# A change to a kernel

A Trainium2 kernel in raw Bass. Each change is traced through the code before it is run; then its result is given, and at the end why.

## The inputs

From the reference program:

~~~python
D_MODEL = 1024
BATCH = 1
SEQ = 128
DEPTH = 2
DEC_BATCH = 1
DEC_SEQ = 512
PAST_LEN = 128
GRID_W = 64
HEAD_DIM = 64
MLA_HEADS = 6
MLA_Q_LORA = 256
MLA_KV_LORA = 128
MLA_NOPE = 64
MLA_ROPE = 32
MLA_V = 64
NA_HEADS = 4
NA_WIN_ROWS = 8
NA_WIN_COLS = 16
GQA_HEADS = 6
GQA_KV_HEADS = 2
MIX_W = MLA_HEADS * MLA_V + NA_HEADS * HEAD_DIM + GQA_HEADS * HEAD_DIM
D_FF = -(-8 * D_MODEL // (3 * 256)) * 256
ROPE_THETA = 10000.0
Q_BLOCK = 128
EPS = 1e-6
NEG_INF = -1e30
OFF_CKV = MLA_Q_LORA
OFF_KROPE = OFF_CKV + MLA_KV_LORA
OFF_NA = OFF_KROPE + MLA_ROPE
OFF_GQA = OFF_NA + 3 * NA_HEADS * HEAD_DIM
OFF_GK = OFF_GQA + GQA_HEADS * HEAD_DIM
OFF_GV = OFF_GK + GQA_KV_HEADS * HEAD_DIM
IN_COLS = OFF_GV + GQA_KV_HEADS * HEAD_DIM
kernel_name = 'hybrid_mla_natten_gqa_diffusion_step'
~~~

The reference program's inputs, by name, type and shape:

~~~text
x_prompt: float32 [1, 128, 1024]
x_sample: float32 [1, 512, 1024]
cache_mla_ckv: float32 [1, 2, 128, 128]
cache_mla_krope: float32 [1, 2, 128, 32]
cache_na_k: float32 [1, 2, 128, 4, 64]
cache_na_v: float32 [1, 2, 128, 4, 64]
cache_gqa_k: float32 [1, 2, 128, 2, 64]
cache_gqa_v: float32 [1, 2, 128, 2, 64]
c: float32 [1, 1024]
c_ctx: float32 [1024]
w_ada: float32 [2, 1024, 6144]
b_ada: float32 [2, 6144]
norm_mix_g: float32 [2, 1024]
norm_ffn_g: float32 [2, 1024]
w_in: float32 [2, 1024, 1824]
mla_q_norm_g: float32 [2, 256]
mla_kv_norm_g: float32 [2, 128]
w_q_up: float32 [2, 256, 576]
w_kv_up: float32 [2, 128, 768]
na_rpb: float32 [2, 4, 15, 31]
gqa_q_norm_g: float32 [2, 64]
gqa_k_norm_g: float32 [2, 64]
w_out: float32 [2, 1024, 1024]
w_gate: float32 [2, 1024, 2816]
w_up: float32 [2, 1024, 2816]
w_down: float32 [2, 2816, 1024]
final_norm_g: float32 [1024]
~~~

## The kernel

This version passes the check below. Parts that the changes do not touch are left out, as marked.

~~~python
from contextlib import ExitStack
import concourse.bass as bass
from concourse import mybir
F32 = mybir.dt.float32
F32R = mybir.dt.float32r
ALU = mybir.AluOpType
ACT = mybir.ActivationFunctionType
AX = mybir.AxisListType
P = 128
DM = 1024
KD = DM // P
LAT, CTX, T = 512, 128, 640
HALF = T // 2
NT = T // P
DEPTH = 2
EPS = 1e-6
GRID_W, ROWS = 64, 8
OFF_CKV, OFF_KR, OFF_NA = 256, 384, 416
# ... lines 19 to 21 left out
G_V = OFF_G + 512
IN_COLS = G_V + 128
IC = 8
ICW = IN_COLS // IC
QW = 576
FF = 2816
# ... lines 28 to 35 stand in the diff
HD_SCALE = 0.125
HEADS = [("na", h) for h in range(4)] + [("mla", h) for h in range(6)] + [("gqa", h) for h in range(6)]
PAIR_TILE = [3, 4, 0, 1, 2, 5, 6, 7]
NH = len(HEADS)
NP = NH // 2
UNITS = 5 * NH
# ... lines 42 to 101 left out
MISC_AT = {s: n for n, s in enumerate(MISC)}
# ... lines 103 to 109 stand in the diff
def v_at(pair):
    return pair if pair < 2 else pair - 3
def last_t_of(g):
    return T_AT[("T", g, 4)]
def build(nc, a, out):
    ctx = ExitStack()
    with ctx:
        def sem(name):
            return ctx.enter_context(nc.semaphore(name))
# ... lines 119 to 130 stand in the diff
        qn_g = sb("qn_g", [P, DEPTH, 2])
# ... lines 132 to 137 left out
        stat = sb("stat", [P, NT, 10])
# ... lines 139 to 146 left out
        rinv = sb("rinv", [P, UNITS])
# ... lines 148 to 153 left out
        s1.close()
        hT = sb("hT", [P, KD, 2, T], F32R)
        s2 = ExitStack()
# ... lines 157 to 163 stand in the diff
        sl = sb("sl", [P, 2, HALF], F32, s3)
        mm = sb("mm", [P, 2, HALF], F32, s3)
        wo_raw = sb("wo_raw", [P, 2, KD, P], F32, s3)
        wo = sb("wo", [P, 2, 2, KD, P], F32R, s3)
        dw_raw = sb("dw_raw", [P, 2, DM], F32, s3)
        s3.close()
        z = sb("z", [P, NT, IN_COLS])
        qm = sb("qm", [P, NT, QW])
        sb("z_end", [P, 32])
# ... lines 173 to 178 stand in the diff
        s4.close()
        s5 = ExitStack()
        gw_raw = sb("gw_raw", [P, 2, KD, 256], F32, s5)
        gw = sb("gw", [P, 2, 2, KD, 256], F32R, s5)
        dw = sb("dw", [P, 2, 2, DM], F32R, s5)
        s5.close()
        V = sb("V", [P, 2, 2, 6, 192], F32R)
        K = sb("K", [P, 2, 2, KEYS], F32R)
        Q = sb("Q", [P, 2, 2, T], F32R)
# ... lines 188 to 193 stand in the diff
        const_in = sem("const_in")
# ... lines 195 to 204 stand in the diff
        ss_done = sem("ss_done")
# ... lines 206 to 212 left out
        wi_in = [sem(f"wi_in{i}") for i in range(2)]
        wi_hi = sem("wi_hi")
# ... lines 215 to 221 stand in the diff
        cstat = sem("cstat")
        cstat_ms = sem("cstat_ms")
# ... lines 224 to 248 left out
        max_ready = sem("max_ready")
# ... lines 250 to 255 stand in the diff
        pv_done = sem("pv_done")
# ... lines 257 to 271 left out
        mm_ready = sem("mm_ready")
# ... lines 273 to 278 stand in the diff
        passed_pe = sem("passed_pe")
        passed_sc = sem("passed_sc")
        passed_po = sem("passed_po")
        y_out = sem("y_out")
        XD = KD + FB * KD
        def settled(eng, passed):
            eng.sem_inc(passed, 1)
# ... lines 286 to 289 left out
        def v_sources(g, q):
            kind, h = HEADS[g]
            pair = g // 2
            res = []
            for slot in range(2):
                c0 = NA_V + 64 * (h + slot) if kind == "na" else G_V + 64 * ((h + slot) // 3)
                cc = 64 * (h + slot) if kind == "na" else 64 * ((h + slot) // 3)
                cache = vc_na if kind == "na" else vc_g
                d0 = 128 * slot
# ... lines 299 to 322 stand in the diff
            elif kind == "na":
                t = probs[:, g % 2, i, 0:(NA_M[i][1] - NA_M[i][0] + 2) * P]
# ... lines 325 to 352 stand in the diff
                    sp.dma_start(kc_na[64 * r:64 * r + 64], a["na_kT"][l]).then_inc(small_in, 16)
                    sp.dma_start(kc_g[64 * r:64 * r + 64], a["g_kT"][l]).then_inc(small_in, 16)
                sp.dma_start(kc_mla[:], a["ckvT"][l]).then_inc(small_in, 16)
# ... lines 356 to 370 stand in the diff
                    sp.dma_start(out[name][l], z[:, tile, c0:c0 + w]).then_inc(kv_out, 16)
# ... lines 372 to 379 stand in the diff
                sp.wait_ge(misc_done, l * NM + NM)
# ... lines 381 to 406 left out
        def _(pe):
            def split_mm(dst, lh, ll, rh, rl, start, stop):
# ... lines 409 to 421 stand in the diff
                    m = pe.matmul(ps[:, j, 0:HALF], ones[:], sq[:, k % 2, j * HALF:(j + 1) * HALF],
                                  start=k == 0, stop=k == KD - 1, skip_group_check=True)
                m.then_inc(ss_done, 1)
            prev7 = [None]
            def take7(l):
                done, per_layer, n = prev7[0]
                pe.wait_ge(done, l * per_layer + n)
            def misc_step(l, what, g):
# ... lines 430 to 466 left out
                else:
                    tiles = [0, 1, 2, 3] if what == "Va" else [4, 5]
                    for n, t in enumerate(tiles):
                        k0 = {4: 640, 5: LAT}.get(t, t * P)
                        src = [wkv[:, q, h * P:(h + 2) * P].rearrange("p (a b) -> p a b", a=2)[:, :, 64:P] for q in range(2)]
                        m = split_mm(ps[:, 7, n * P:(n + 1) * P], ckvT[:, 0, k0:k0 + P], ckvT[:, 1, k0:k0 + P],
# ... lines 473 to 489 stand in the diff
                        n = c * NT + t
                        if c == 0 and t == 0:
                            for k in range(KD):
                                pe.wait_ge(h_ready, l * 2 * KD + k + 1)
                                m = split_mm(ps[:, 0, 0:ICW], hT[:, k, 0, 0:P], hT[:, k, 1, 0:P],
# ... lines 495 to 497 left out
                        if n >= 6:
                            pe.wait_ge(z_done, l * IC * NT + n - 5)
                        for k in range(KD):
                            m = split_mm(ps[:, n % 6, 0:ICW], hT[:, k, 0, t * P:(t + 1) * P], hT[:, k, 1, t * P:(t + 1) * P],
# ... lines 502 to 508 stand in the diff
                    for t in range(4):
# ... lines 510 to 532 left out
                for s in SCHED:
                    if s[0] == "S":
                        _, g, i = s
# ... lines 536 to 551 left out
                        for n, (bank, c0, w, k0) in enumerate(parts):
                            dst = ps[:, bank, c0:c0 + w]
                            first = c0 == 0
                            if kind == "mla":
                                m = split_mm(dst, Q[0:96, gb, 0, qs], Q[0:96, gb, 1, qs], K[0:96, gb, 0, k0:k0 + w],
                                             K[0:96, gb, 1, k0:k0 + w], first, True)
                            else:
                                pe.matmul(dst, Q[:, gb, 0, qs], K[:, gb, 0, k0:k0 + w], start=first, stop=False,
                                          skip_group_check=True)
# ... lines 561 to 574 stand in the diff
                        for i in range(a0, a1 + 1):
# ... lines 576 to 583 left out
                        def pv(g=g, mt=mt, n=n, a0=a0, a1=a1):
                            pair, slot = g // 2, g % 2
                            if slot == 0 and mt == 0:
                                if kind_of_pair(pair) == "mla":
                                    pe.wait_ge(misc_done, l * NM + MISC_AT[("Vb", 2 * pair)] + 1)
                                else:
                                    pe.wait_ge(v_ready, l * NV + v_at(pair) + 1)
                                if pair > 0:
                                    pe.wait_ge(o_ready, l * NP + pair)
# ... lines 593 to 596 left out
                            m = split_mm(ps[:, 6, cols], lh, ll, pT[:, n % 2, 0, cols], pT[:, n % 2, 1, cols],
                                         slot == 0 and mt == 0, False)
                            m.then_inc(pv_done, 1)
                        pending.append(pv)
# ... lines 601 to 607 stand in the diff
                        m.then_inc(pT_ps, 1)
                        flush()
                        def pvp(pair=pair, n=n):
# ... lines 611 to 625 left out
                for o in range(KD):
# ... lines 627 to 634 stand in the diff
                            m = split_mm(ps[:, 2 + 2 * (o % 3) + j, 0:HALF], wo[:, o % 2, 0, k, :], wo[:, o % 2, 1, k, :],
# ... lines 636 to 684 left out
        def _(sc):
# ... lines 686 to 712 left out
            def misc_hi_part(l, what, g):
# ... lines 714 to 735 left out
                else:
                    pair = g // 2
                    if what == "Va" and pair >= 2:
                        sc.wait_ge(pv_done, l * TS + T_AT[("TP", pair - 2)] + 1)
                    t0, n = (0, 4) if what == "Va" else (4, 2)
                    dst = v_slots(pair, 0, t0, n)
                    i = sc.activation(dst, ps[:, 7, 0:n * P].rearrange("p (t a b) -> p t a b", t=n, a=2), ACT.Copy)
                i.then_inc(misc_hi, 1)
            def exponentials(l, u):
# ... lines 745 to 747 left out
                sc.wait_ge(max_ready, l * UNITS + u + 1)
                if i == 0 and g >= 2:
                    sc.wait_ge(pT_ps, l * TS + last_t_of(g - 2) + 1)
                if i == 4:
                    if g >= 2:
                        sc.wait_ge(pT_ps, l * TS + T_AT[("TP", g // 2 - 1)] + 1)
                    src, dst = ps[:, bk, 0:P], probs_p[:, g % 2, :]
                elif kind == "na":
                    w = (NA_M[i][1] - NA_M[i][0] + 2) * P
                    src, dst = ps[:, bk, 0:w], probs[:, g % 2, i, 0:w]
                else:
# ... lines 759 to 772 stand in the diff
                    if c >= 2:
# ... lines 774 to 779 stand in the diff
                    for t in range(NT):
# ... lines 781 to 797 stand in the diff
                        sc.activation(stat[:, :, 0:2], stat[:, :, 0:2], ACT.Sqrt).then_inc(cstat_rms, 1)
                sc.wait_ge(z_done, l * IC * NT + IC * NT)
# ... lines 800 to 802 left out
                for e in range(4):
# ... lines 804 to 807 left out
                    if e < 2:
                        sc.activation(cqT[:, e, 0, 0:LAT], ps[:, e, :], ACT.Copy, scale=qn_g[:, l, e:e + 1]).then_inc(cT_hi, 1)
                    elif e == 2:
                        sc.activation(ckvT[:, 0, 0:LAT], ps[:, e, :], ACT.Copy).then_inc(cT_hi, 1)
# ... lines 812 to 823 left out
                for s in SCHED:
# ... lines 825 to 827 left out
                    elif s[0] in ("T", "TP"):
# ... lines 829 to 837 left out
                        sc.activation(pT[:, n % 2, 0, c0:c1], ps[:, 4 + n % 2, c0:c1], ACT.Copy).then_inc(pT_hi, 1)
                    elif s[0] == "OUT":
                        pair = s[1]
                        o = PAIR_TILE[pair]
                        sc.wait_ge(pv_done, l * TS + T_AT[("TP", pair)] + 1)
                        sc.activation(hT[:, o, 0, 0:LAT], ps[:, 6, :], ACT.Copy)
                        sc.activation(hT[:, o, 0, LAT:T], ps[:, 7, 0:P], ACT.Copy).then_inc(o_hi, 1)
                    elif s[0] == "C":
                        cached_keys(l, s[1])
# ... lines 847 to 852 stand in the diff
# ... lines 853 to 855 left out
                        sc.activation(ztmp[:], z[:, t, OFF_G:G_V], ACT.Square).then_inc(gsq, 1)
                    elif s[0] == "GR":
                        sc.wait_ge(cstat_ms, 2 * l + 2)
                        sc.activation(stat[:, :, 2:10], stat[:, :, 2:10], ACT.Sqrt).then_inc(cstat_rms, 1)
                    elif s[0] == "V":
                        g = s[1]
                        pair = g // 2
                        if pair >= 2:
                            sc.wait_ge(pv_done, l * TS + T_AT[("TP", pair - 2)] + 1)
# ... lines 865 to 884 left out
                def ffn_block(b, last):
# ... lines 886 to 889 left out
                    for j in range(2):
# ... lines 891 to 893 left out
                        for hf_ in range(2):
                            sc.wait_ge(mm_ready, base + 2 * j + hf_ + 1)
                            sc.activation(act[:, j, 0, hf_ * HALF:(hf_ + 1) * HALF], mm[:, hf_], ACT.Copy).then_inc(act_hi, 1)
# ... lines 897 to 903 left out
            for k in range(KD):
                if k >= 2:
                    sc.wait_ge(ss_done, DEPTH * 2 * KD + k - 1)
                sc.activation(sq[:, k % 2], x[:, k], ACT.Square).then_inc(sq_ready, 1)
            rms(DEPTH * 2 + 1)
        @block.vector
        def _(ve):
            def f(t):
                return t.bitcast(F32)
# ... lines 913 to 923 stand in the diff
            def mean_square(n, ss):
                ve.wait_ge(ss_done, ss)
                ve.tensor_scalar(rstd[:].rearrange("p (a b) -> p a b", a=2), ps[:, 0:2, 0:HALF], 1.0 / DM, EPS,
                                 ALU.mult, ALU.add).then_inc(ms_ready, 1)
                ve.wait_ge(rms_ready, n)
                ve.reciprocal(rstd[:], rstd[:]).then_inc(rstd_ready, 1)
            def modulated(l, nrm):
                base = l * 2 * KD + nrm * KD
                for k in range(KD):
                    ve.wait_ge(tn_ready, base + k + 1)
                    if k == 0:
                        ve.wait_ge(coef_done, 2 * l + nrm + 1)
# ... lines 936 to 952 left out
            def cached_keys(l, g):
                kind, h = HEADS[g]
                gb = g % 2
                if kind == "na":
                    n, src, r = g, kc_na[0:64, h, :], slice(0, 64)
                elif kind == "gqa":
                    n, src, r = g - 4, kc_g[0:64, h // 3, :], slice(0, 64)
                elif h < 2:
                    n, src, r = g, kc_pe[64:96, :], slice(64, 96)
# ... lines 962 to 967 left out
            def misc_lo_part(l, what, g):
# ... lines 969 to 971 left out
                if what in ("Qa", "Qb"):
                    c0, c1 = (0, LAT) if what == "Qa" else (LAT, T)
                    if kind == "mla":
                        r, dst, scale = slice(0, 96), Q[0:96, gb, 1, c0:c1], MLA_SCALE
                    else:
                        r, dst, scale = slice(0, 64), Q[64:P, gb, 0, c0:c1], HD_SCALE
# ... lines 978 to 990 left out
                else:
                    pair = g // 2
                    t0, n = (0, 4) if what == "Va" else (4, 2)
# ... lines 994 to 1007 stand in the diff
                    lo(wi[:, c % 2, 1], wi_raw[:, c % 2], wi[:, c % 2, 0]).then_inc(wi_ready, 1)
                wi_split(0)
                wi_split(1)
# ... lines 1011 to 1019 stand in the diff
                ve.wait_ge(cstat_rms, 2 * l + 1)
                ve.reciprocal(stat[:, :, 0:2], stat[:, :, 0:2]).then_inc(cstat, 1)
                ve.wait_ge(cstat, 2 * l + 1)
                ve.wait_ge(small_in, (l + 1) * 160)
                for t in range(NT):
                    ve.tensor_scalar(z[:, t, 0:256], z[:, t, 0:256], stat[:, t, 0:1], None, ALU.mult)
                    ve.scalar_tensor_tensor(out=z[:, t, OFF_CKV:OFF_KR], in0=z[:, t, OFF_CKV:OFF_KR],
                                            scalar=stat[:, t, 1:2], in1=kv_g[:], op0=ALU.mult, op1=ALU.mult).then_inc(c_norm, 1)
                cached_keys(l, 0)
                misc_lo_part(l, "Ka", 0)
                for e in range(4):
                    if e == 2:
                        misc_lo_part(l, "Qa", 0)
                    ve.wait_ge(cT_hi, l * 4 + e + 1)
                    if e < 2:
                        ve.scalar_tensor_tensor(out=cqT[:, e, 1, 0:LAT], in0=ps[:, e, :], scalar=qn_g[:, l, e:e + 1],
                                                in1=f(cqT[:, e, 0, 0:LAT]), op0=ALU.mult, op1=ALU.subtract).then_inc(cT_ready, 1)
# ... lines 1037 to 1047 left out
                for s in SCHED:
                    if s[0] == "S":
                        _, g, i = s
                        kind = HEADS[g][0]
# ... lines 1052 to 1061 stand in the diff
                            w = (NA_M[i][1] - NA_M[i][0] + 1) * P
                            if i == 0:
                                ve.wait_ge(bias_ready, l * 4 + g + 1)
                            ve.tensor_tensor(ps[:, bk, 0:w], ps[:, bk, 0:w], bias_h[:, g % 2, NA_OFF[i]:NA_OFF[i] + w],
                                             ALU.add).then_inc(biased, 1)
                            ve.wait_ge(biased, l * 16 + 4 * g + i + 1)
                            src = ps[:, bk, 0:w + P]
                        else:
                            src = ps[:, bk:bk + 2, 0:HALF]
# ... lines 1071 to 1082 left out
                    elif s[0] == "OUT":
                        pair = s[1]
# ... lines 1085 to 1164 left out
        def _(po):
            def rotate(own, n, d, view, cos, sin, tmp):
# ... lines 1167 to 1170 left out
                for b in range(2):
                    po.tensor_tensor(t4[:, :, :, b, :], halves[:, :, :, 1 - b, :],
                                     s4[:, :, b, :].unsqueeze(1).broadcast_to([P, n, 2, w]), ALU.mult).then_inc(pool_own, 1)
                po.wait_ge(pool_own, own + 2)
                po.tensor_tensor(view, view, cos.unsqueeze(1).broadcast_to([P, n, d]), ALU.mult).then_inc(pool_own, 1)
                po.wait_ge(pool_own, own + 3)
                return po.tensor_tensor(view, view, tmp, ALU.add)
            OWN = 3 * 12
            po.memset(ones[:], 1.0).then_inc(ones_set, 1)
            def modulated(base, n):
                po.wait_ge(rstd_ready, n)
                for k in range(KD):
                    if k >= 2:
                        po.wait_ge(h_ready, base + k - 1)
                    po.tensor_tensor(tn[:, k % 2], x[:, k], rstd[:], ALU.mult).then_inc(tn_ready, 1)
            def window(l, h):
# ... lines 1187 to 1194 stand in the diff
                settled(po, passed_po)
                zeros = V[:, 0, 0, 0, 64:P].bitcast(F32)
                po.memset(bass.AP(tensor=zeros.tensor, offset=zeros.offset, ap=[list(zeros.ap[0]), [192, 24], [1, 64]]),
                          0.0).then_inc(vz_done, 1)
                turned = 0
                for s in SCHED:
                    if s[0] == "BM":
                        h = s[1]
                        po.wait_ge(win_in, 16 * (4 * l + h + 1))
                        if h >= 2:
                            po.wait_ge(max_ready, l * UNITS + 5 * (h - 1))
                        for n in range(4):
# ... lines 1207 to 1210 left out
                            src = bass.AP(tensor=w.tensor, offset=w.offset + WIN - 1 - 15 * kc0,
# ... lines 1212 to 1220 left out
                    elif s[0] in ("KR", "QR"):
                        t = s[1]
                        if t == 0 and s[0] == "KR":
                            po.wait_ge(kv_out, l * 64 + 64)
                        if t == 0 and s[0] == "QR":
                            po.wait_ge(qm_done, l * 2 * NT + 2 * NT)
                        if turned:
                            po.wait_ge(q_roped, l * 8 + turned)
# ... lines 1229 to 1232 left out
                        tmp = rstd[:, 0:32 * n].rearrange("p (h d) -> p h d", h=n)
                        rotate(l * OWN + 3 * turned, n, 32, view, rope[:, t, 0, 64:96], rope[:, t, 1, 64:96],
                               tmp).then_inc(q_roped, 1)
# ... lines 1236 to 1242 stand in the diff
                        view = z[:, t, OFF_G:G_V].rearrange("p (h d) -> p h d", h=8)
                        tmp = ztmp[:].rearrange("p (h d) -> p h d", h=8)
                        if t:
                            po.wait_ge(g_roped, l * 4 + t)
                        rotate(l * OWN + 24 + 3 * t, 8, 64, view, rope[:, t, 0, 0:64], rope[:, t, 1, 0:64], tmp).then_inc(g_roped, 1)
                        po.wait_ge(g_roped, l * 4 + t + 1)
                po.wait_ge(coef_done, 2 * l + 2)
# ... lines 1250 to 1272 left out
    return rope, mask, np.eye(P, dtype=np.float32)
def kernel(**inputs):
# ... lines 1275 to 1280 left out
    xs = g["x_sample"][0].reshape(ROWS, GRID_W, DM).transpose(1, 0, 2).reshape(LAT, DM)
    rpb = np.pad(g["na_rpb"].transpose(0, 1, 3, 2), ((0, 0), (0, 0), (16, 16), (0, 0)))
    rpb = rpb.reshape(DEPTH, 4, 63 * 15)[:, :, ::-1]
# ... lines 1284 to 1290 stand in the diff
        "qn_g": feat(g["mla_q_norm_g"]).transpose(2, 0, 1),
        "kv_g": g["mla_kv_norm_g"],
        "g8": np.concatenate([np.tile(g["gqa_q_norm_g"], (1, 6)), np.tile(g["gqa_k_norm_g"], (1, 2))], 1),
# ... lines 1294 to 1297 left out
        "g_kT": g["cache_gqa_k"][0].transpose(0, 3, 2, 1),
# ... lines 1299 to 1305 stand in the diff
            "o_nav": (DEPTH, P, 256), "o_gk": (DEPTH, P, P), "o_gv": (DEPTH, P, P)}
    nc = bacc.Bacc("TRN2", target_bir_lowering=False, num_devices=1)
    arrays = {k: np.ascontiguousarray(v) for k, v in arrays.items()}
# ... lines 1309 to 1318 left out
~~~

## The check

Each version is built for the chip and then run in the instruction-level simulator with its race detector on. The run must end, and the outputs must be finite and agree with the reference within bounds. A version can fail by a data race, a semaphore race, a deadlock, NaN or inf, wrong values, a read of memory that it has not written, or a refusal by the build. The simulator fills memory that was never written with NaN and refuses most reads of bytes that still belong to an earlier tile.

## Change 1, to the kernel above

~~~diff
--- before.py
+++ after.py
@@ -28,8 +28,15 @@
 FB = FF // 256
 NADA = 48
 ADA1 = 16
-ADA_RING = 2
-ADA_RING1 = 10
+POOL_ADA1 = [2, 5, 8, 11, 14]
+POOL_ADA2 = [t for t in range(ADA1, NADA) if (t - ADA1) % 16 % 2 and (t - ADA1) % 16 < 15]
+DVE_ADA1 = [t for t in range(ADA1) if t not in POOL_ADA1]
+DVE_ADA2 = [t for t in range(ADA1, NADA) if t not in POOL_ADA2]
+DVE_RING1, DVE_RING2, POOL_RING = 7, 2, 2
+PSUMS = 2 * (len(POOL_ADA1) + len(POOL_ADA2))
+NDVE = NADA - PSUMS // 2
+DVE_GROUP = 3
+POOL_GROUP = 2
 KEYS = 768
 WIN = 713
 MLA_SCALE = 96.0 ** -0.5
@@ -103,7 +110,6 @@
 NM = len(MISC)
 T_AT = {s: n for n, s in enumerate([s for s in SCHED if s[0] in ("T", "TP")])}
 S_AT = {s: n for n, s in enumerate([s for s in SCHED if s[0] == "S"])}
-ADA_AT = {2 * n: t for n, t in enumerate(range(ADA1, NADA))}
 NV = 5
 def kind_of_pair(pair):
     return HEADS[2 * pair][0]
@@ -119,12 +125,10 @@
         def sb(name, shape, dt=F32, scope=ctx):
             return scope.enter_context(nc.sbuf_tensor(name, shape, dt))
         x = sb("x", [P, KD, T])
-        ada_w = sb("ada_w", [P, ADA_RING, KD, P])
+        ada_w = sb("ada_w", [P, DVE_RING2, DM])
         mod = sb("mod", [P, NADA, 2])
         coef = sb("coef", [P, 2, KD, 2])
         rstd = sb("rstd", [P, T])
-        cond = sb("cond", [P, KD, 2])
-        silu_c = sb("silu_c", [P, KD, 2])
         b_ada = sb("b_ada", [P, DEPTH, NADA])
         norm_g = sb("norm_g", [P, DEPTH, 2, KD])
         fin_g = sb("fin_g", [P, KD])
@@ -157,7 +161,9 @@
         sq = sb("sq", [P, 2, T], F32, s2)
         tn = sb("tn", [P, 2, T], F32, s2)
         hf = sb("hf", [P, T], F32, s2)
-        ada_w1 = sb("ada_w1", [P, ADA_RING1 - ADA_RING, KD, P], F32, s2)
+        ada_w1 = sb("ada_w1", [P, DVE_RING1 - DVE_RING2, DM], F32, s2)
+        sb("pad_z", [P, NT * IN_COLS - 5 * T - (DVE_RING1 - DVE_RING2) * DM], F32, s2)
+        ada_wp = sb("ada_wp", [P, POOL_RING, DM], F32, s2)
         s2.close()
         s3 = ExitStack()
         act = sb("act", [P, 2, 2, T], F32R, s3)
@@ -173,6 +179,9 @@
         s4 = ExitStack()
         wi_raw = sb("wi_raw", [P, 2, KD, ICW], F32, s4)
         wi = sb("wi", [P, 2, 2, KD, ICW], F32R, s4)
+        s6 = ExitStack()
+        silu_c = sb("silu_c", [P, 2, DM], F32, s6)
+        s6.close()
         cqT = sb("cqT", [P, 2, 2, T], F32R, s4)
         wq_raw = sb("wq_raw", [P, 2, QW], F32, s4)
         wq = sb("wq", [P, 2, 2, QW], F32R, s4)
@@ -188,6 +197,9 @@
         pT = sb("pT", [P, 2, 2, 512], F32R)
         probs = sb("probs", [P, 2, 4, T])
         probs_p = sb("probs_p", [P, 2, P])
+        s7 = ExitStack()
+        product = sb("product", [P, DM], F32, s7)
+        s7.close()
         ztmp = sb("ztmp", [P, 512])
         wkv_raw = sb("wkv_raw", [P, KEYS])
         ps = ctx.enter_context(nc.psum_tensor("ps", [P, 8, 512], F32))
@@ -195,10 +207,13 @@
         x_in = sem("x_in")
         small_in = sem("small_in")
         ones_set = sem("ones_set")
+        cond_in = sem("cond_in")
         silu_done = sem("silu_done")
-        ada_in = [sem(f"ada_in{i}") for i in range(ADA_RING)]
-        ada_in1 = [sem(f"ada_in1_{i}") for i in range(ADA_RING1)]
-        ada_ps = sem("ada_ps")
+        dve_in1 = [sem(f"dve_in1_{i}") for i in range(DVE_RING1)]
+        dve_in2 = [sem(f"dve_in2_{i}") for i in range(DVE_RING2)]
+        pool_in = [sem(f"pool_in{i}") for i in range(POOL_RING)]
+        product_ready = sem("product_ready")
+        product_summed = sem("product_summed")
         ada_done = sem("ada_done")
         coef_done = sem("coef_done")
         sq_ready = sem("sq_ready")
@@ -215,7 +230,8 @@
         wi_ready = sem("wi_ready")
         z_ps = sem("z_ps")
         z_done = sem("z_done")
-        wqk_in = sem("wqk_in")
+        wq_in = sem("wq_in")
+        wkv_in = sem("wkv_in")
         wqk_hi = sem("wqk_hi")
         wq_ready = sem("wq_ready")
         wkv_ready = sem("wkv_ready")
@@ -250,6 +266,7 @@
         exp_done = sem("exp_done")
         rinv_ready = sem("rinv_ready")
         p_ready = sem("p_ready")
+        p3_ready = sem("p3_ready")
         pT_ps = sem("pT_ps")
         pT_hi = sem("pT_hi")
         pT_ready = sem("pT_ready")
@@ -273,6 +290,7 @@
         act_hi = sem("act_hi")
         act_ready = sem("act_ready")
         dve_own = sem("dve_own")
+        dots = sem("dots")
         pool_own = sem("pool_own")
         act_own = sem("act_own")
         y_ready = sem("y_ready")
@@ -299,24 +317,30 @@
                 res.append((V[:, pair % 2, q, 0:NT, d0:d0 + 64], z[:, 0:NT, c0:c0 + 64], V[:, pair % 2, 0, 0:NT, d0:d0 + 64]))
                 res.append((V[:, pair % 2, q, 5, d0:d0 + 64], cache[:, cc:cc + 64], V[:, pair % 2, 0, 5, d0:d0 + 64]))
             return res
-        def ada_slot(t):
-            if t < ADA1:
-                slot = t % ADA_RING1
-                per_layer = len(range(slot, ADA1, ADA_RING1))
-                where = ada_w[:, slot] if slot < ADA_RING else ada_w1[:, slot - ADA_RING]
-                return where, ada_in1[slot], lambda l: 16 * (l * per_layer + t // ADA_RING1 + 1)
-            return (ada_w[:, t % ADA_RING], ada_in[t % ADA_RING],
-                    lambda l: 16 * (l * ((NADA - ADA1) // ADA_RING) + (t - ADA1) // ADA_RING + 1))
-        def ada_out(t):
-            return ps[:, 6 + t % 2, 0:2] if t < ADA1 else ps[:, 1, HALF:HALF + 2]
+        def dve_slot(t):
+            tiles, ring, arrived = (DVE_ADA1, DVE_RING1, dve_in1) if t < ADA1 else (DVE_ADA2, DVE_RING2, dve_in2)
+            n = tiles.index(t)
+            slot = n % ring
+            per_layer = len(range(slot, len(tiles), ring))
+            where = ada_w[:, slot] if slot < DVE_RING2 else ada_w1[:, slot - DVE_RING2]
+            return where, arrived[slot], lambda l: 16 * (l * per_layer + n // ring + 1)
+        def pool_slot(t):
+            tiles = POOL_ADA1 + POOL_ADA2
+            n = tiles.index(t)
+            slot = n % POOL_RING
+            per_layer = len(range(slot, len(tiles), POOL_RING))
+            return ada_wp[:, slot], pool_in[slot], lambda l: 16 * (l * per_layer + n // POOL_RING + 1), n
         def in_flight(u, lag):
             return ([u - lag] if u >= lag else []) + (list(range(UNITS - lag, UNITS)) if u == UNITS - 1 else [])
         def reciprocals(ve, l, u):
             for w in in_flight(u, 2):
                 ve.wait_ge(exp_done, l * UNITS + w + 1)
                 ve.reciprocal(rinv[:, w:w + 1], rsum[:, w:w + 1]).then_inc(rinv_ready, 1)
-        def norm_unit(po, l, u):
+                norm_unit(ve, l, w, (3,))
+        def norm_unit(po, l, u, tiles):
             g, i = u // 5, u % 5
+            if i not in tiles:
+                return
             kind = HEADS[g][0]
             if i == 4:
                 t = probs_p[:, g % 2, :]
@@ -325,28 +349,46 @@
             else:
                 t = probs[:, g % 2, i, :]
             po.wait_ge(rinv_ready, l * UNITS + u + 1)
-            settled(po, passed_po)
-            po.tensor_scalar(t, t, rinv[:, u:u + 1], None, ALU.mult).then_inc(p_ready, 1)
+            if i == 3:
+                po.tensor_scalar(t, t, rinv[:, u:u + 1], None, ALU.mult).then_inc(p3_ready, 1)
+            else:
+                settled(po, passed_po)
+                po.tensor_scalar(t, t, rinv[:, u:u + 1], None, ALU.mult).then_inc(p_ready, 1)
         @block.sync
         def _(sp):
-            for dst, src in ((cond, a["cond"]), (b_ada, a["b_ada"]), (norm_g, a["norm_g"]), (fin_g, a["fin_g"]),
+            for dst, src in ((b_ada, a["b_ada"]), (norm_g, a["norm_g"]), (fin_g, a["fin_g"]),
                              (qn_g, a["qn_g"]), (rope, a["rope"]), (mask, a["mask"]), (ident, a["ident"])):
                 sp.dma_start(dst[:], src).then_inc(const_in, 16)
             for k in range(KD):
                 sp.dma_start(x[:, k, :], a["x"][k * P:(k + 1) * P, :]).then_inc(x_in, 16)
             def ada_load(l, t):
-                if t < ADA1:
-                    if t >= ADA_RING1:
-                        sp.wait_ge(ada_ps, l * NADA + t - ADA_RING1 + 1)
+                if t in POOL_ADA1 + POOL_ADA2:
+                    dst, arrived, _, n = pool_slot(t)
+                    if n >= POOL_RING:
+                        sp.wait_ge(product_summed, l * PSUMS + 2 * (n - POOL_RING) + 2)
+                elif t < ADA1:
+                    dst, arrived, _ = dve_slot(t)
+                    n = DVE_ADA1.index(t)
+                    if n >= DVE_RING1:
+                        sp.wait_ge(dots, 2 * (l * NDVE + n - DVE_RING1 + 1))
                 else:
-                    sp.wait_ge(ada_ps, l * NADA + t - ADA_RING + 1)
-                dst, arrived, _ = ada_slot(t)
-                sp.dma_start(dst, a["w_ada"][l, :, t * P:(t + 1) * P]
-                             .rearrange("(k p) n -> p k n", p=P)).then_inc(arrived, 16)
+                    dst, arrived, _ = dve_slot(t)
+                    n = len(DVE_ADA1) + DVE_ADA2.index(t)
+                    sp.wait_ge(dots, 2 * (l * NDVE + n - DVE_RING2 + 1))
+                sp.dma_start(dst, a["w_adaT"][l, t * P:(t + 1) * P, :]).then_inc(arrived, 16)
+            def wi_load(l, c):
+                if c >= 2:
+                    sp.wait_ge(wi_ready, l * IC + c - 1)
+                sp.dma_start(wi_raw[:, c % 2], a["w_in"][l, :, c * ICW:(c + 1) * ICW]
+                             .rearrange("(k p) n -> p k n", p=P)).then_inc(wi_in[c % 2], 16)
             with sp.Fori(0, DEPTH) as l:
                 sp.wait_ge(x_done, l * XD + 1)
-                for t in range(ADA_RING1):
+                sp.dma_start(silu_c[:], a["cond"].unsqueeze(0).broadcast_to([P, 2, DM])).then_inc(cond_in, 16)
+                for t in range(ADA1):
                     ada_load(l, t)
+                    if t == 8:
+                        wi_load(l, 0)
+                wi_load(l, 1)
                 sp.dma_start(kv_g[:], a["kv_g"][bass.ts(l, 1), :].to_broadcast([P, P])).then_inc(small_in, 16)
                 sp.dma_start(g8[:], a["g8"][bass.ts(l, 1), :].to_broadcast([P, 512])).then_inc(small_in, 16)
                 for r in range(2):
@@ -356,15 +398,18 @@
                 sp.dma_start(kc_pe[64:96, :], a["krT"][l]).then_inc(small_in, 16)
                 sp.dma_start(vc_na[:], a["na_v"][l]).then_inc(small_in, 16)
                 sp.dma_start(vc_g[:], a["g_v"][l]).then_inc(small_in, 16)
-                for t in range(ADA_RING1, ADA1):
-                    ada_load(l, t)
-                for c in range(IC):
+                for c in range(1, IC):
+                    if c + 1 < IC:
+                        wi_load(l, c + 1)
+                    if c == 1:
+                        sp.dma_start(wq_raw[:], a["w_q_up"][l].rearrange("(k p) n -> p k n", p=P)).then_inc(wq_in, 16)
                     if c >= 2:
-                        sp.wait_ge(wi_ready, l * IC + c - 1)
-                    sp.dma_start(wi_raw[:, c % 2], a["w_in"][l, :, c * ICW:(c + 1) * ICW]
-                                 .rearrange("(k p) n -> p k n", p=P)).then_inc(wi_in[c % 2], 16)
-                sp.dma_start(wq_raw[:], a["w_q_up"][l].rearrange("(k p) n -> p k n", p=P)).then_inc(wqk_in, 16)
-                sp.dma_start(wkv_raw[:], a["w_kv_up"][l]).then_inc(wqk_in, 16)
+                        for t in DVE_ADA2[DVE_GROUP * (c - 2):DVE_GROUP * (c - 1)]:
+                            ada_load(l, t)
+                    for t in POOL_ADA2[POOL_GROUP * (c - 1):POOL_GROUP * c]:
+                        ada_load(l, t)
+                sp.wait_ge(product_summed, (l + 1) * PSUMS)
+                sp.dma_start(wkv_raw[:], a["w_kv_up"][l]).then_inc(wkv_in, 16)
                 tile = NT - 1
                 sp.wait_ge(z_done, l * IC * NT + IC * NT)
                 for name, c0, w in (("o_kr", OFF_KR, 32), ("o_nak", NA_K, 256), ("o_nav", NA_V, 256), ("o_gv", G_V, P)):
@@ -372,8 +417,6 @@
                 sp.wait_ge(c_norm, l * NT + NT)
                 sp.dma_start(out["o_ckv"][l], z[:, tile, OFF_CKV:OFF_KR]).then_inc(norm_out, 16)
                 for s in SCHED:
-                    if s[0] == "S" and S_AT[s] in ADA_AT:
-                        ada_load(l, ADA_AT[S_AT[s]])
                     if s[0] == "GZ" and s[1] == NT - 1:
                         sp.wait_ge(g_norm, l * NT + NT)
                         sp.dma_start(out["o_gk"][l], z[:, tile, G_K:G_V]).then_inc(norm_out, 16)
@@ -409,13 +452,6 @@
                 pe.matmul(dst, lh, rh, start=start, stop=False, skip_group_check=True)
                 pe.matmul(dst, lh, rl, start=False, stop=False, skip_group_check=True)
                 return pe.matmul(dst, ll, rh, start=False, stop=stop, skip_group_check=True)
-            def ada_tile(l, t):
-                w, arrived, count = ada_slot(t)
-                pe.wait_ge(arrived, count(l))
-                for k in range(KD):
-                    m = pe.matmul(ada_out(t), w[:, k, :], silu_c[:, k, :],
-                                  start=k == 0, stop=k == KD - 1)
-                m.then_inc(ada_ps, 1)
             def sum_squares(base, k):
                 pe.wait_ge(sq_ready, base + k + 1)
                 for j in range(2):
@@ -473,17 +509,12 @@
                                      src[0], src[1], True, True)
                 m.then_inc(misc_ps, 1)
                 prev7[0] = (misc_done, NM, MISC_AT[(what, g)] + 1)
-            pe.wait_ge(silu_done, 1)
             pe.wait_ge(ones_set, 1)
-            pe.wait_ge(const_in, 16 * 8)
+            pe.wait_ge(const_in, 16 * 7)
             with pe.Fori(0, DEPTH) as l:
                 pe.wait_ge(x_done, l * XD + 1)
                 for k in range(KD):
                     sum_squares(l * 2 * KD, k)
-                for t in range(ADA1):
-                    if t >= 2:
-                        pe.wait_ge(ada_done, l * NADA + t - 1)
-                    ada_tile(l, t)
                 for c in range(IC):
                     pe.wait_ge(wi_ready, l * IC + c + 1)
                     for t in range(NT):
@@ -502,7 +533,7 @@
                                          wi[:, c % 2, 0, k, :], wi[:, c % 2, 1, k, :], k == 0, k == KD - 1)
                         m.then_inc(z_ps, 1)
                 pe.wait_ge(z_done, l * IC * NT + IC * NT)
-                prev7[0] = (ada_done, NADA, ADA1)
+                prev7[0] = (ada_done, 2, 2)
                 misc_step(l, "Ka", 0)
                 pe.wait_ge(c_norm, l * NT + NT)
                 for e in range(3):
@@ -561,14 +592,13 @@
                                 m = pe.matmul(dst, Q[:, gb, 0, qs], K[:, gb, 1, k0:k0 + w], start=False, stop=True,
                                               skip_group_check=True)
                         m.then_inc(s_ready, 1)
-                        if u in ADA_AT:
-                            ada_tile(l, ADA_AT[u])
                     elif s[0] == "T":
                         _, g, mt = s
                         kind = HEADS[g][0]
                         n = T_AT[s]
                         if mt == 0:
-                            pe.wait_ge(p_ready, l * UNITS + 5 * g + 4)
+                            pe.wait_ge(p_ready, l * 4 * NH + 4 * g + 3)
+                            pe.wait_ge(p3_ready, l * NH + g + 1)
                         if n >= 2:
                             pe.wait_ge(pT_ready, l * TS + n - 1)
                         a0, a1 = na_range(mt) if kind == "na" else (0, 3)
@@ -601,7 +631,7 @@
                     elif s[0] == "TP":
                         pair = s[1]
                         n = T_AT[s]
-                        pe.wait_ge(p_ready, l * UNITS + 10 * pair + 10)
+                        pe.wait_ge(p_ready, l * 4 * NH + 8 * pair + 8)
                         pe.wait_ge(pT_ready, l * TS + n - 1)
                         for slot in range(2):
                             m = pe.transpose(ps[:, 4 + n % 2, slot * P:(slot + 1) * P], probs_p[:, slot, :], ident[:])
@@ -627,8 +657,6 @@
                     pe.wait_ge(wo_ready, l * KD + o + 1)
                     if o >= 3:
                         pe.wait_ge(x_done, l * XD + 1 + o - 2)
-                    elif o == 0:
-                        pe.wait_ge(ada_done, l * NADA + NADA)
                     for j in range(2):
                         for k in range(KD):
                             cols = slice(j * HALF, (j + 1) * HALF)
@@ -759,14 +787,23 @@
                     src = ps[:, bk:bk + 2, 0:HALF]
                     dst = probs[:, g % 2, i, :].rearrange("p (a b) -> p a b", a=2)
                 sc.activation(dst, src, ACT.Exp, bias=negmax[:, u:u + 1], accum_out=rsum[:, u:u + 1]).then_inc(exp_done, 1)
-            sc.wait_ge(const_in, 16 * 8)
-            sc.activation(silu_c[:], cond[:], ACT.Silu).then_inc(silu_done, 1)
+            sc.wait_ge(const_in, 16 * 7)
+            def sum_product(l, n, q):
+                t = (POOL_ADA1 + POOL_ADA2)[n]
+                v = ada_wp[:, n % POOL_RING] if q else product[:]
+                sc.wait_ge(product_ready, l * PSUMS + 2 * n + q + 1)
+                sc.activation(v, v, ACT.Copy, accum_out=mod[:, t, q:q + 1]).then_inc(product_summed, 1)
             with sc.Fori(0, DEPTH) as l:
+                sc.wait_ge(cond_in, 16 * l + 16)
+                sc.activation(silu_c[:], silu_c[:], ACT.Silu).then_inc(silu_done, 1)
                 for k in range(KD):
                     sc.wait_ge(x_done, l * XD + 1)
                     if k >= 2:
                         sc.wait_ge(ss_done, l * 2 * KD + k - 1)
                     sc.activation(sq[:, k % 2], x[:, k], ACT.Square).then_inc(sq_ready, 1)
+                for n in range(2):
+                    sum_product(l, n, 0)
+                    sum_product(l, n, 1)
                 rms(l * 2 + 1)
                 def wi_split(c):
                     sc.wait_ge(wi_in[c % 2], 16 * (l * (IC // 2) + c // 2 + 1))
@@ -774,6 +811,9 @@
                         sc.wait_ge(z_ps, l * IC * NT + (c - 1) * NT)
                     sc.activation(wi[:, c % 2, 0], wi_raw[:, c % 2], ACT.Copy).then_inc(wi_hi, 1)
                 wi_split(0)
+                for n in range(2, len(POOL_ADA1)):
+                    sum_product(l, n, 0)
+                    sum_product(l, n, 1)
                 wi_split(1)
                 modulated(l, 0)
                 for c in range(IC):
@@ -781,17 +821,19 @@
                         n = c * NT + t
                         sc.wait_ge(z_ps, l * IC * NT + n + 1)
                         sc.activation(z[:, t, c * ICW:(c + 1) * ICW], ps[:, n % 6, 0:ICW], ACT.Copy).then_inc(z_done, 1)
+                        if c >= 1 and t < 2 * POOL_GROUP:
+                            sum_product(l, len(POOL_ADA1) + POOL_GROUP * (c - 1) + t // 2, t % 2)
                     if c + 2 < IC:
                         wi_split(c + 2)
                     if c == 3:
-                        sc.wait_ge(wqk_in, 32 * l + 32)
+                        sc.wait_ge(wq_in, 16 * l + 16)
                         sc.activation(wq[:, :, 0, :], wq_raw[:], ACT.Copy).then_inc(wqk_hi, 1)
                     if c == 5:
                         sc.wait_ge(z_done, l * IC * NT + 2 * NT)
                         for t in range(NT):
-                            sc.activation(ztmp[:, 0:256], z[:, t, 0:256], ACT.Square, accum_out=stat[:, t, 0:1]).then_inc(act_own, 1)
+                            sc.activation(rstd[:, 0:256], z[:, t, 0:256], ACT.Square, accum_out=stat[:, t, 0:1]).then_inc(act_own, 1)
                             sc.wait_ge(act_own, l * 2 * NT + 2 * t + 1)
-                            i = sc.activation(ztmp[:, 0:P], z[:, t, OFF_CKV:OFF_KR], ACT.Square, accum_out=stat[:, t, 1:2])
+                            i = sc.activation(rstd[:, 0:P], z[:, t, OFF_CKV:OFF_KR], ACT.Square, accum_out=stat[:, t, 1:2])
                             i.then_inc(act_own, 1)
                             sc.wait_ge(act_own, l * 2 * NT + 2 * t + 2)
                         sc.wait_ge(cstat_ms, 2 * l + 1)
@@ -847,6 +889,8 @@
                     elif s[0] == "M":
                         misc_hi_part(l, *s[1:])
                     elif s[0] == "WK":
+                        sc.wait_ge(wkv_in, 16 * l + 16)
+                        settled(sc, passed_sc)
                         sc.activation(wkv[:, 0], wkv_raw[:], ACT.Copy).then_inc(wqk_hi, 1)
                         sc.activation(ckvT[:, 0, LAT:640], kc_mla[:], ACT.Copy).then_inc(wqk_hi, 1)
                     elif s[0] == "GS":
@@ -913,11 +957,24 @@
             def lo(dst, src, hi):
                 return ve.tensor_tensor(dst, src, f(hi), ALU.subtract)
             def ada(l, t):
-                ve.wait_ge(ada_ps, l * NADA + t + 1)
-                ve.tensor_scalar(mod[:, t, :], ada_out(t), b_ada[:, l, t:t + 1], None, ALU.add).then_inc(ada_done, 1)
+                w, arrived, count = dve_slot(t)
+                ve.wait_ge(arrived, count(l))
+                junk = ps[:, 6:8, :].rearrange("p a b -> p (a b)")
+                for q in range(2):
+                    own = 2 * (l * NDVE + (DVE_ADA1 + DVE_ADA2).index(t)) + q
+                    if q or t:
+                        ve.wait_ge(dots, own)
+                    i = ve.scalar_tensor_tensor(out=junk, in0=w, scalar=1.0, in1=silu_c[:, q], op0=ALU.mult,
+                                                op1=ALU.mult, accum_out=mod[:, t, q:q + 1])
+                    i.then_inc(dots, 1)
+            def ada_bias(l, t0, t1, summed):
+                ve.wait_ge(product_summed, l * PSUMS + summed)
+                ve.wait_ge(dots, 2 * (l * NDVE + len([t for t in DVE_ADA1 + DVE_ADA2 if t < t1])))
+                ve.tensor_tensor(mod[:, t0:t1, :], mod[:, t0:t1, :],
+                                 b_ada[:, l, t0:t1].unsqueeze(2).broadcast_to([P, t1 - t0, 2]), ALU.add).then_inc(ada_done, 1)
             def coefs(l, nrm):
                 t0 = 24 * nrm + 8
-                ve.wait_ge(ada_done, l * NADA + t0 + KD)
+                ve.wait_ge(ada_done, 2 * l + nrm + 1)
                 ve.scalar_tensor_tensor(out=coef[:, nrm], in0=mod[:, t0:t0 + KD, :], scalar=1.0,
                                         in1=norm_g[:, l, nrm, :].unsqueeze(2).broadcast_to([P, KD, 2]),
                                         op0=ALU.add, op1=ALU.mult).then_inc(coef_done, 1)
@@ -994,14 +1051,18 @@
                     src = ps[:, 7, 0:n * P].rearrange("p (t a b) -> p t a b", t=n, a=2)
                     i = lo(v_slots(pair, 1, t0, n), src, v_slots(pair, 0, t0, n))
                 i.then_inc(misc_done, 1)
-            ve.wait_ge(const_in, 16 * 8)
+            ve.wait_ge(const_in, 16 * 7)
             ve.wait_ge(x_in, 16 * KD)
             ve.sem_inc(x_done, 1)
             ve.sem_inc(act_ready, 1)
             with ve.Fori(0, DEPTH) as l:
+                ve.wait_ge(silu_done, l + 1)
+                for t in DVE_ADA1[:6]:
+                    ada(l, t)
                 mean_square(2 * l + 1, l * 2 * KD + KD)
-                for t in range(ADA1):
+                for t in DVE_ADA1[6:]:
                     ada(l, t)
+                ada_bias(l, 0, ADA1, 2 * len(POOL_ADA1))
                 coefs(l, 0)
                 def wi_split(c):
                     ve.wait_ge(wi_hi, l * IC + c + 1)
@@ -1011,9 +1072,13 @@
                 modulated(l, 0)
                 for c in range(2, IC):
                     wi_split(c)
+                    for t in DVE_ADA2[DVE_GROUP * (c - 2):DVE_GROUP * (c - 1)]:
+                        ada(l, t)
                     if c == 5:
                         ve.wait_ge(wqk_hi, 3 * l + 1)
                         lo(wq[:, :, 1, :], wq_raw[:], wq[:, :, 0, :]).then_inc(wq_ready, 1)
+                ada_bias(l, ADA1, NADA, PSUMS)
+                coefs(l, 1)
                 ve.wait_ge(act_own, (l + 1) * 2 * NT)
                 ve.tensor_scalar(stat[:, :, 0:1], stat[:, :, 0:1], 1.0 / 256, EPS, ALU.mult, ALU.add)
                 ve.tensor_scalar(stat[:, :, 1:2], stat[:, :, 1:2], 1.0 / P, EPS, ALU.mult, ALU.add).then_inc(cstat_ms, 1)
@@ -1052,10 +1117,6 @@
                         u = S_AT[s]
                         bk = 2 * (u % 2)
                         ve.wait_ge(s_ready, l * UNITS + u + 1)
-                        if u in ADA_AT:
-                            ada(l, ADA_AT[u])
-                            if ADA_AT[u] == 24 + 15:
-                                coefs(l, 1)
                         if i == 4:
                             src = ps[:, bk, 0:P]
                         elif kind == "na":
@@ -1187,8 +1248,22 @@
                 v = a["rpb"][l, h, :]
                 src = bass.AP(tensor=v.tensor, offset=v.offset, ap=[[15, 16], [1, 8], [1, WIN]])
                 po.dma_start(win[:, 0:WIN], src).then_inc(win_in, 16)
+            def ada(l, t):
+                w, arrived, count, n = pool_slot(t)
+                po.wait_ge(arrived, count(l))
+                if n:
+                    po.wait_ge(product_summed, l * PSUMS + 2 * n - 1)
+                settled(po, passed_po)
+                po.tensor_tensor(product[:], w, silu_c[:, 0], ALU.mult).then_inc(product_ready, 1)
+                po.wait_ge(product_ready, l * PSUMS + 2 * n + 1)
+                po.tensor_tensor(w, w, silu_c[:, 1], ALU.mult).then_inc(product_ready, 1)
             with po.Fori(0, DEPTH) as l:
+                po.wait_ge(silu_done, l + 1)
+                for t in POOL_ADA1:
+                    ada(l, t)
                 modulated(l * 2 * KD, 2 * l + 1)
+                for t in POOL_ADA2:
+                    ada(l, t)
                 po.wait_ge(z_done, l * IC * NT + IC * NT)
                 window(l, 0)
                 po.wait_ge(wi_ready, l * IC + IC)
@@ -1236,7 +1311,7 @@
                         turned += 1
                     elif s[0] == "S":
                         for u in in_flight(S_AT[s], 2):
-                            norm_unit(po, l, u)
+                            norm_unit(po, l, u, (0, 1, 2, 4))
                     elif s[0] == "GZ" and s[1] < 4:
                         t = s[1]
                         po.wait_ge(g_norm, l * NT + t + 1)
@@ -1284,7 +1359,7 @@
     feat = lambda v: v.reshape(*v.shape[:-1], -1, P)
     arrays = {
         "x": np.concatenate([xs, g["x_prompt"][0]], 0).T,
-        "cond": np.stack([feat(g["c"][0]), feat(g["c_ctx"])], -1).transpose(1, 0, 2),
+        "cond": np.stack([g["c"][0], g["c_ctx"]]),
         "b_ada": feat(g["b_ada"]).transpose(2, 0, 1),
         "norm_g": np.stack([feat(g["norm_mix_g"]), feat(g["norm_ffn_g"])], 1).transpose(3, 0, 1, 2),
         "fin_g": feat(g["final_norm_g"]).T,
@@ -1299,7 +1374,7 @@
         "na_v": g["cache_na_v"][0].reshape(DEPTH, P, 256),
         "g_v": g["cache_gqa_v"][0].reshape(DEPTH, P, P),
         "rpb": rpb,
-        "w_ada": g["w_ada"], "w_in": g["w_in"], "w_q_up": g["w_q_up"], "w_kv_up": g["w_kv_up"],
+        "w_adaT": g["w_ada"].transpose(0, 2, 1), "w_in": g["w_in"], "w_q_up": g["w_q_up"], "w_kv_up": g["w_kv_up"],
         "w_out": g["w_out"], "w_gate": g["w_gate"], "w_up": g["w_up"], "w_down": g["w_down"],
     }
     outs = {"o_y": (DM, T), "o_ckv": (DEPTH, P, P), "o_kr": (DEPTH, P, 32), "o_nak": (DEPTH, P, 256),
~~~

### Trace

1. Hunks in order.
- Constants: 16+32 ada tiles split between Pool and DVE; rings 7, 2, 2; `PSUMS`, `NDVE`.
- `ADA_AT` removed.
- Buffers: `ada_w` [P,2,DM]; `ada_w1` 5 slots, `pad_z`, `ada_wp` in s2; `silu_c` in s6 over `cqT`/`wq_raw`; `product` in s7 over `ztmp`/`wkv_raw`.
- Semaphores: `cond_in`, `dve_in1/2`, `pool_in`, `product_ready`, `product_summed`, `wq_in`, `wkv_in`, `p3_ready`, `dots`; `ada_ps` removed.
- `norm_unit` split: tile 3 on DVE, the rest on Pool.
- SP: loads reordered. PE: ada matmuls removed; `const_in` 7.
- Scalar: SiLU per layer, `sum_product`, scratch moved to `rstd`.
- DVE: dots into PSUM banks 6-7, `ada_bias`, `coefs(l, 1)` earlier.
- Pool: products. Host: `w_adaT`, `cond` [2,1024].

2. Counts. `POOL_ADA1` has 5. For t from 16 to 47, (t-16)%16 odd and below 15 gives 1,3,...,13: seven per 16, so 14. `PSUMS` = 2*19 = 38, `NDVE` = 48-19 = 29: `DVE_ADA1` 11, `DVE_ADA2` 18. Groups: c=2..7 give 6*3 = 18 DVE; c=1..7 give 7*2 = 14 Pool. The numbers agree.

3. Ring counters. `dve_slot` phase 1 has n=0..10 over 7 slots: slots 0-3 twice, 4-6 once; `per_layer` uses that range. Phase 2: 18 over 2, nine each. Pool: 19 over 2, ten and nine. Phase 2 reuses `ada_w` slots 0,1 last used by phase 1 n=7,8. Its first load n=11 waits `dots >= 2*(l*29+10)`, i.e. dots through index 9, covering n=7; n=12 waits through index 10, covering n=8. That closes the reuse.
Next layer: slots reload after `x_done >= l*XD+1`, which follows the previous layer's end.

4. DVE order of dots. `ada` waits `dots >= own`, with own = 2*(l*29+index)+q, each dot after the previous. `if q or t`: t=0 is index 0, as 0 is not in the Pool list. For l=1, t=0, q=0 there is no wait: junk write against the prior layer's banks 6-7? The intervening FFN has DVE ops on x, counted by `x_done`, and long-settled work. Scalar and PE uses of banks 6,7 in the previous layer are a question: `silu_done >= l+1` comes from scalar after `cond_in`, whose DMA was issued after `x_done >= l*XD+1`, the previous layer's last x update, so those are behind.

5. Junk banks 6-7 in one DVE instruction: 1024 fp32 = 4 KiB, two banks. DVE writes fp32, its inputs are SBUF `w` and `silu_c`, both legal starting in partition 0. PE in this span uses banks 0-1 for `sum_squares` and `n % 6` for z, so 6-7 are free. First PE use of bank 7 is `misc_step("Ka")`, `take7` with `(ada_done, 2, 2)`: waits `ada_done >= l*2+2`. `ada_bias` increments twice per layer, the second time after waiting for all the layer's `dots`. Banks 6,7 are closed. Bank 6 in PE's `qm` matmuls comes after that same wait.

6. Cond. `cond_in` at l: `silu_c` DMA [P,2,DM] from a broadcast [2,1024]; rows per partition 8 KiB. Does overwriting `silu_c` at l=1 collide with `cqT`/`wq_raw` users? Previous layer's reads of `cqT` end before attention finishes; `x_done` comes after. s6 opens after `wi`; s4 continues with `cqT` at the same address. `silu_c` is 8192 bytes; `cqT` is 2*2*640*4 = 10240. So `silu_c` fits inside `cqT` alone, and `wq_raw` is clear. Then `wq_raw` load at c=1 needs no order with `silu_c`.
`cqT` writes by scalar at e=0 come after scalar's own z_done; DVE's last `silu_c` read must be done. Scalar e=0 activation follows PE's e matmuls, which follow the `ada_done` wait, itself after all dots; Pool's reads are behind `product_summed`. Closed. But s4 also overlays s5 (`gw_raw`, `gw`, `dw`) or others: FFN buffers from the previous layer. `gw_raw` is 16 KiB, `gw` 32 KiB, and `dw` follows, while `wi_raw` is 2*8*ICW*4. IN_COLS: OFF_NA 416 + 768 = 1184, +384+128+128 = 1824, ICW 228; `wi_raw` 14592, `wi` 29184; total 43776, so `silu_c` spans 43776 to 51968, over `gw` (16384-49152) and `dw` (49152 on). PE's last reads of `dw` precede the last x update, on which `x_done` depends. Closed.

7. `wi_load(l, 0)` now runs at t==8 of layer l, after `x_done`; wi_raw over `gw_raw`, same status. `wi_load(l, c>=2)` waits `wi_ready >= l*8+c-1`: freed slot c-2. Good. `wi_in` counts four each per layer.

8. Deadlock on SP. Layer start: t=0..15 with waits: Pool n=2 (t=8) waits `product_summed >= 2`; Pool n=0 needs t=2 loaded. Scalar sums n=0,1 before `rms`, needing nothing later. t=11 waits 4, t=14 waits 6. The third sum sits after `rms(l*2+1)` and `wi_split(0)`. `rms` waits `ms_ready` from DVE `mean_square`, after dots of the first six, loaded early (t=0,1,3,4,6,7). `wi_split(0)` needs `wi_in[0]`, load issued after t=8, and t=8 needs only two sums. Then DVE index 7 (t=10) waits dots of index 0; fine. t=14 waits `product_summed >= 6`, sum n=2 after `wi_split(0)`: its load is already issued. No cycle.
Middle: c=1: `wi_load(2)` waits `wi_ready >= l*8+1`, given by DVE `wi_split(0)` after `coefs`. Pool tiles n=5,6: waits 2*(n-2)+2 = 8, 10, all phase 1 sums. c=2: `wi_load(3)` needs `wi_ready` 2; DVE tiles n=11.. : third, n=13, waits 2*12 = 24, dots of index 11, run after DVE `wi_split(2)`, whose raw was loaded at c=1. Pool n=7,8 wait 12, 14: sums n=5,6 at scalar c=1, t=0..3; PE z c=1 needs `wi_split(1)`. Fine. c=7: DVE n=28 waits index 26; Pool n=17,18 wait sums n=15,16 at scalar c=6. DVE after `wi_split(7)` runs the last three. Scalar `wi_split(c+2)` comes after its c sums, whose loads are issued in SP step c; SP step c needs `wi_ready` c and DVE dots for c-1 groups. At c=3, the third of the DVE tiles waits for index n-2, run after `wi_split(3)`; raw 3 was loaded at c=2, and scalar `wi_split(3)` sits after scalar c=1. No cycle.

9. Pool chain. `product` single buffer: next waits `product_summed >= 2n-1`, sum of (n-1,q=0). Second multiply is in place on `w` after the first product's `product_ready`. Pool `modulated` before `POOL_ADA2` needs `rstd_ready`; scalar sums 5.. come after, and DVE `mean_square` precedes. Fine. Does `tn_ready` from Pool depend on POOL_ADA1's five sums? Scalar does those before `modulated(l, 0)`. Good. Layer 1, n=0: no wait on `product`/`ztmp`/`wkv_raw` users, but `silu_done` covers them.

10. Aliases. `ada_wp` must lie beyond z: s2 bytes before are 5*T (sq, tn, hf) floats plus 5*DM plus pad = NT*IN_COLS, so `ada_wp` starts exactly at z's end, over `qm` (5*576=2880 floats) and `z_end`; 2048 fits. pad is 9120-3200-5120 = 800. `ada_w1` at 3200..8320 lies in z. Scalar's z writes start after `modulated`: who guards `ada_w1`? DVE finished phase 1 dots before `coefs`/`modulated`, via `h_ready`, then z_ps. Closed. `qm` writes come after DVE/PE work following `ada_done`, hence sums.

11. Scratch `rstd` at scalar c==5. DVE `rstd` readers: Pool `modulated` tn multiplies; z at c=5 depends on all `h_ready`. Pool `rotate` uses `rstd` as tmp later, after `qm_done`/`kv_out`. Closed. Successive square writes to `rstd[:, 0:256]` are ordered by `act_own`. `product` aliases `ztmp` (512) and `wkv_raw` first 512 floats; `wkv_raw` load waits `product_summed >= (l+1)*38`. `ztmp` use GS is after scalar's own sums.

12. `wkv_raw` reload for l=1: after x_done. WK waits `wkv_in`; `wqk_hi` counts 3 per layer kept. DVE lo of `wkv_raw` follows `wqk_hi`.

13. p3 path. DVE `reciprocals` then waits `rinv_ready >= l*80+w+1` and scales tile 3. PE waits `p_ready >= 64l+4g+3`: Pool order in each head is 0,1,2,4, so 3 means tile 2. TP: 8*pair+8. `p3_ready >= 16l+g+1`. Does DVE in-order `rinv` wait self-satisfy? Yes. Scalar reuse of probs waits `pT_ps`, behind both. PE's `p_ready` and `p3_ready` waits for its tile-3 reads stand at `mt == 0`. Does DVE delaying deadlock? It waits only on its own increment.

14. Accumulated `mod` writes: `ada_bias(0,16,10)` waits `product_summed >= 38l+10` and dots 2*(29l+11). In-place add is legal; `coefs` waits `ada_done >= 2l+nrm+1`. But mod[:, 16:24] (gate) and 40:48 are read later by DVE after `ada_done` l*2+2; PE's o==0 wait removed, whose consumers are DVE ops after its own `ada_bias`, with coefs(l,1) waiting. In layer 1, sums write `mod` after `x_done`. Closed.

15. `settled(sc, passed_sc)` and `settled(po, ...)` add sem_incs on counters nobody printed waits for. Removed waits: SBUF cost: `cond`/`silu_c` freed, and s7 fits 1280 floats ≥ 1024. DMA broadcast `[P,2,DM]`, `accum_out` one-element slices of `mod` are legal. `x_done`-less scalar ordering: SiLU in place after `cond_in`.

16. Weighing: the riskiest new access is the junk dot writing banks 6-7 while PE owns them later, closed by `prev7[0] = (ada_done, 2, 2)`; next is `product` over `wkv_raw`, closed by `sp.wait_ge(product_summed, (l + 1) * PSUMS)`. No fault is found in the printed lines; residual doubt lies in left-out lines and alias ends. The forecast is a pass.

Verdict before the run: it passes the check (chance of passing: 77 in 100).

### Result

The version deadlocked.

~~~text
DeadlockException: Deadlock detected!
simulate(): machine quiescent with 41 timeline(s) still parked — deadlock:
  core 0 I-10294: parked on SemWait { wait: SyncWait { sync_type: semaphore, id: 118, ant_name: Some("product_summed"), wait_mode: sem_ge_reg, wait_value: None, wait_reg: Some("SP_tmp_562") }, receive_overhead_ns: 0 }
  core 0 I-10401: parked on SemWait { wait: SyncWait { sync_type: semaphore, id: 118, ant_name: Some("product_summed"), wait_mode: sem_ge_reg, wait_value: None, wait_reg: Some("DVE_tmp_7497") }, receive_overhead_ns: 11 }
  core 0 I-1777: parked on SemWait { wait: SyncWait { sync_type: semaphore, id: 135, ant_name: Some("z_done"), wait_mode: sem_ge_reg, wait_value: None, wait_reg: Some("PE_tmp_1774") }, receive_overhead_ns: 29 }
~~~

## Trying a fix

The message parks SP and DVE on `product_summed` and PE on `z_done`. In chunk c == 5 Scalar takes the squares, then stops at `sc.wait_ge(cstat_ms, 2 * l + 1)`. It has by then summed products n = 0 to 14, so `product_summed` is 38l + 30. DVE increments `cstat_ms` only after `ada_bias(l, ADA1, NADA, PSUMS)`, which the change put in front and which waits for 38l + 38. The last eight sums belong to Scalar chunks 6 and 7: a cycle. SP at n = 17 needs 38l + 34, and PE at n = 36 needs `z_done` 40l + 31 where 40l + 30 is reached. A repair can let DVE signal `cstat_ms` before waiting for those sums. Moving the bias and `coefs(l, 1)` behind that signal leaves both before the "Ka" handshake that needs `ada_done`.

~~~diff
--- before.py
+++ after.py
@@ -1078,9 +1078,9 @@
                         ve.wait_ge(wqk_hi, 3 * l + 1)
                         lo(wq[:, :, 1, :], wq_raw[:], wq[:, :, 0, :]).then_inc(wq_ready, 1)
-                ada_bias(l, ADA1, NADA, PSUMS)
-                coefs(l, 1)
                 ve.wait_ge(act_own, (l + 1) * 2 * NT)
                 ve.tensor_scalar(stat[:, :, 0:1], stat[:, :, 0:1], 1.0 / 256, EPS, ALU.mult, ALU.add)
                 ve.tensor_scalar(stat[:, :, 1:2], stat[:, :, 1:2], 1.0 / P, EPS, ALU.mult, ALU.add).then_inc(cstat_ms, 1)
+                ada_bias(l, ADA1, NADA, PSUMS)
+                coefs(l, 1)
                 ve.wait_ge(cstat_rms, 2 * l + 1)
                 ve.reciprocal(stat[:, :, 0:2], stat[:, :, 0:2]).then_inc(cstat, 1)
~~~

DVE has already run `wi_split(7)` and all its dots, so `cstat_ms` depends only on Scalar's squares. Scalar then leaves chunk 5, its sums of chunks 6 and 7 release SP, and `product_summed` reaches 38l + 38. No count or buffer changes, and `ada_done` still comes before PE's "Ka" step and the reuse of banks 6 and 7. The remaining risk is a race or alias fault beyond the old stopping point, in attention or in layer 1. Chance of passing: 77 in 100.

The patched version passed the check.

The run confirms that signalling `cstat_ms` before the wait for all sums frees both layers; the patched version was not run on a chip. It cures the fault and keeps the change's work split. DVE's reciprocal of the statistics still stands behind all 38 sums. Moving Scalar's `cstat_ms` wait and square root past chunk 7 would also break the cycle (not run). "SP at n = 17 needs 38l + 34" is false: 2 * (17 - 2) + 2 gives 38l + 32.

## Why change 1 failed

The rule that decides the case comes from the code: an engine runs its stream in order, so a wait put in front of an increment delays everyone who waits for that increment. Before the change DVE waited only for `act_own` between its last `wi_split` and the `cstat_ms` increment, and Scalar owed no sums behind its own wait. The Trainium skill's "Debugging Trainium Hangs" lists unsatisfiable semaphore waits as a cause, so a chip would hang too (not run).

The trace in hindsight. Step 8 is where it went wrong. It concludes for the last trips that "Pool n=17,18 wait sums n=15,16 at scalar c=6", which is the right count, and then closes with "No cycle". It assumed that the scalar engine reaches c = 6. It followed SP, Pool and the `wi_split` calls, but not the wait inside the scalar loop between c = 5 and c = 6: `sc.wait_ge(cstat_ms, 2 * l + 1)`.

Step 11 visited that block, but only for its `rstd` scratch.

Step 14 put numbers on the first call, `ada_bias(0,16,10)`, and never on the second, which the diff adds just above the printed `cstat_ms` increment. Comparing the sums that this call needs with those Scalar has made by the end of c = 5 would have shown the hang. The patched version changes only the order of those DVE lines.

The tile, ring and `PSUMS` counts in steps 2, 3 and 8 recount correctly. Two placements are misstated, without bearing on the hang: step 1 puts `silu_c` over `wq_raw` too, though it fits inside `cqT` as step 6 finds, and step 10 puts `ada_wp` over `z_end` too, though its 2048 floats end inside the 2880 of `qm`.

To carry over. When a change adds a wait for a count in front of an existing increment on the same engine, find who waits for that increment and check that no part of the count is still owed behind that wait, directly or through another engine.
